# A change to a kernel

A Trainium2 kernel in raw Bass. Each change is traced through the code before it is run; then its result is given, and at the end why.

## The inputs

From the reference program:

~~~python
D_MODEL = 1024
BATCH = 1
SEQ = 1024
DEPTH = 1
D_MIX = D_MODEL
D_RWKV = D_MIX // 2
D_CONV = D_MIX - D_RWKV
HEAD_DIM = 64
N_RWKV_HEADS = D_RWKV // HEAD_DIM
N_CONV_GROUPS = D_CONV // HEAD_DIM
W_LORA = 32
A_LORA = 32
V_LORA = 32
G_LORA = 96
CONV_WIDTH = 31
FFN_CONV_WIDTH = 3
D_FF = 2816
GLU_COLS = 2 * D_CONV
RWKV_COLS = 3 * D_RWKV + W_LORA + A_LORA + G_LORA
COLS_FIRST = GLU_COLS + RWKV_COLS
COLS_REST = COLS_FIRST + V_LORA
RMS_EPS = 1e-6
LN_EPS = 1e-5
GN_EPS = 64e-5
CHUNK = 64
N_META = 16
PAD = CHUNK - N_META
A_KDIM = 128
A_HEADS = D_MODEL // A_KDIM
A_FDIM = A_HEADS * A_KDIM
A_WIDTH = D_MODEL // 2
A_VDIM = A_WIDTH // A_HEADS
POOL_WINDOWS = (2, 4, 8, 16)
B_GROUPS = 4
B_WIDTH = D_MODEL // 2
B_GDIM = B_WIDTH // B_GROUPS
N_BRANCH = 2
SPLITS = (A_FDIM, 2 * A_FDIM, 2 * A_FDIM + A_WIDTH, 2 * A_FDIM + 2 * A_WIDTH,
          2 * A_FDIM + 2 * A_WIDTH + B_WIDTH, 2 * A_FDIM + 2 * A_WIDTH + B_WIDTH + D_MODEL)
CONV_W = 3
EPS = 1e-6
def setup_inputs(seed=0):
    out = dict(first_inputs(seed))
    for name, value in second_inputs(seed + 1).items():
        if name != "x":
            out[name + "_2"] = value
    return out
def setup_inputs(seed=0):
    import zlib
    import numpy as np
    out = dict(_drawn_inputs(seed))
    spreads = {}
    factors = {'decay_up': 3.453,
     'lnx_b': 8.0,
     'cconv_b': 4.359,
     'cln_b': 8.0,
     'ffn_conv_b': 6.46,
     'meta_tokens_2': 4.113,
     'lb_logits_2': 3.359,
     'norm1_g_2': 2.817,
     'b_f_2': 8.0,
     'head_norm_g_2': 5.998,
     'conv_b_2': 64.0,
     'pool_scale_2': 2.812,
     'norm2_g_2': 8.0}
    for name, (base, spread) in spreads.items():
        noise = np.random.default_rng([zlib.crc32(name.encode()), seed]).standard_normal(out[name].shape)
        drawn = base * np.exp(spread * noise) if base else spread * noise
        out[name] = __import__('jax').numpy.asarray(drawn.astype(out[name].dtype))
    for name, factor in factors.items():
        out[name] = (out[name] * factor).astype(out[name].dtype)
    return out
~~~

## The kernel

This version passes the check below. Parts that the changes do not touch are left out, as marked.

~~~python
import itertools
from collections import namedtuple
from contextlib import ExitStack
import concourse.bass as bass
from concourse import mybir
import numpy as np
ALU = mybir.AluOpType
ACT = mybir.ActivationFunctionType
AX = mybir.AxisListType
F32 = mybir.dt.float32
F32R = mybir.dt.float32r
P = 128
T = 1024
D = 1024
# ... lines 15 to 24 left out
H = 8
# ... lines 26 to 50 left out
PIECES, FIRST, ROWS = param_rows()
# ... lines 52 to 78 left out
class Made:
    def __init__(self, sem, names):
        self.sem, self.names, self.before, self.turn, self.next = sem, list(names), list(names), len(names), 0
    def order(self, names):
        self.before, self.names = self.names, list(names)
    def fill(self, eng, j, names):
        assert self.next == len(names)
        self.skip(eng, j, self.turn - len(names))
    def start(self, eng):
        eng.sem_inc(self.sem, self.turn)
    def skip(self, eng, j, n):
        eng.wait_ge(self.sem, (j + 1) * self.turn + self.next)
        eng.sem_inc(self.sem, n)
        self.next = (self.next + n) % self.turn
    def by(self, instruction, name):
        assert self.names[self.next] == name, (self.names[self.next], name)
        self.next = (self.next + 1) % self.turn
        instruction.then_inc(self.sem, 1)
    def wait(self, eng, j, name, back=0):
        names = self.before if back else self.names
        eng.wait_ge(self.sem, (j + 1 - back) * self.turn + names.index(name) + 1)
# ... lines 100 to 113 left out
class Scope:
    used = []
    def __init__(self, nc, tag, side="left", at=None):
        self.nc, self.tag, self.side, self.at, self.ctx = nc, tag, side, at, ExitStack()
# ... lines 118 to 121 left out
    def sb(self, name, shape, dt=F32):
        if self.at is None:
            return self.ctx.enter_context(self.nc.sbuf_tensor(f"{self.tag}_{name}", shape, dt, side=self.side))
# ... lines 125 to 127 left out
    def ps(self, name, shape, dt=F32):
        return self.ctx.enter_context(self.nc.psum_tensor(f"{self.tag}_{name}", shape, dt))
# ... lines 130 to 177 left out
def first_norm(nc, ins, consts, table, ident, turned, x_src, gain, hi, lo, col_mu, col_landed, following):
    with Scope(nc, "norm1", at=TOKENS1) as s:
# ... lines 180 to 222 left out
        def scalar(act):
            def statistics(i):
# ... lines 225 to 227 left out
                nc.scalar.activation(stds[:, i:i + 1], sums[:, i:i + 1], ACT.Sqrt, scale=1.0 / D,
                                     bias=eps[:]).then_inc(std_ready, 1)
# ... lines 230 to 244 left out
        def vector(dve):
# ... lines 246 to 251 left out
            def split(i):
                dve.wait_ge(hi_ready, i + 1)
                nc.vector.tensor_tensor(lo[:, :, columns(i)], turned[i % 2][:], hi[:, :, columns(i)].bitcast(F32),
                                        ALU.subtract).then_inc(lo_ready, 1)
# ... lines 256 to 297 left out
class Stream:
    def __init__(self, s, projected, spare):
        self.raw = s.sb("w_raw", [P, KD, P])
# ... lines 301 to 303 left out
        self.landed = [s.sem(f"w_landed{e}") for e in range(2)]
# ... lines 305 to 311 left out
    def load(self, sp, n, slot, src, first=False):
# ... lines 313 to 317 left out
    def split_hi(self, nc, act, n, turn, slot, m=P, first=False):
        act.wait_ge(self.landed[slot], 16 * (turn + 1))
        if not first:
            act.wait_ge(self.product_ready, n - 1)
        nc.scalar.activation(self.hi[:, slot, :, 0:m], self.raw_of(n, m), ACT.Copy).then_inc(
            self.hi_ready, 1)
    def split_lo(self, eng, tensor_tensor, n, slot, m=P):
        eng.wait_ge(self.hi_ready, n + 1)
        tensor_tensor(self.lo[:, slot, :, 0:m], self.raw_of(n, m),
                                self.hi[:, slot, :, 0:m], ALU.subtract).then_inc(self.lo_ready, 1)
# ... lines 328 to 335 left out
def first_projections(nc, ins, table, col_mu, col_landed, hi, lo, c, rkv, low, conv, projected, quarter0):
# ... lines 337 to 342 left out
    with Scope(nc, "proj1", at=WEIGHTS1) as s:
# ... lines 344 to 393 left out
        def scalar(act):
# ... lines 395 to 397 left out
            def shift(n):
# ... lines 399 to 405 left out
                nc.scalar.activation(shifted[0:m, 1:1 + T], flat[n % 2][0:m, :], ACT.Copy,
                                     scale=mu).then_inc(shifted_ready, 1)
            def seed(f):
                act.wait_ge(st.psum_free, 2 * f + 2)
                column, bias = FIRST["cconv_w"] + f, FIRST["cconv_b"] + f
                nc.scalar.activation(conv[:, f, :], c[:, f, 0:T], ACT.Identity, scale=table[:, column:column + 1],
                                     bias=table[:, bias:bias + 1]).then_inc(projected.seeded, 1)
# ... lines 413 to 428 left out
        def vector(dve):
            def split_lo(n):
                st.split_lo(dve, nc.vector.tensor_tensor, n, n % 2, rows(n))
            def shift(n):
                kind, j, m = order[n - GLU]
                dst = rkv[:, j, :] if kind == "rkv" else low[0:m, j, :]
                column = j if kind == "rkv" else 12 + j
# ... lines 436 to 444 left out
            taps = first_taps(nc, dve, table, c, conv, projected)
# ... lines 446 to 468 left out
def first_taps(nc, dve, table, c, conv, projected):
    todo = iter([(f, t) for f in range(4) for t in range(min(f, 1), CONVW)])
    def taps(n):
        for f, t in itertools.islice(todo, n):
            column = FIRST["cconv_w"] + 4 * t + f
            if t == 0:
                bias = FIRST["cconv_b"] + f
                nc.vector.tensor_scalar(conv[:, f, :], c[:, f, 0:T], table[:, column:column + 1],
                                        table[:, bias:bias + 1], ALU.mult, ALU.add).then_inc(projected.tapped, 1)
# ... lines 478 to 484 left out
RAWS = 3
EARLY = 4
# ... lines 487 to 521 left out
def early_wout_buffers(nc, w, hi, lo, rkv, conv):
    def at(offset, name, dt=F32R):
        return Scope(nc, "wout1", at=offset).sb(name, [P, D], dt)
    raw = [at(offset, f"raw{e}", F32) for e, offset in enumerate(WOUT1_SLOTS[2 * EARLY:])]
# ... lines 526 to 530 left out
def recurrence1(nc, ins, consts, table, ident, rkv, low, c, conv, projected, wout):
    place = quarter_pieces()
    CONSTS_LANDED = 16 * 8
    with Scope(nc, "rec1") as s:
# ... lines 535 to 553 left out
        slots = [WEIGHTS1 + n * KD * P * 4 for n in range(7)]
        lba, xt, lm1, xx, lm0, kk, tt = (at(slots[n]).sb(name, shape) for n, (name, shape) in enumerate((
# ... lines 556 to 658 left out
        def sync(sp):
# ... lines 660 to 667 left out
            for n, k in enumerate(WOUT1_ORDER[0:EARLY + RAWS]):
                if n >= RAWS:
                    sp.wait_ge(wout_lo_ready, n - RAWS + 1)
                sp.dma_start(wout.raw[n % RAWS][:], wout.w[k * P:(k + 1) * P, :]).then_inc(wout_landed[n % RAWS], 16)
# ... lines 672 to 713 left out
        def gpsimd(pool):
# ... lines 715 to 726 left out
            for n in range(EARLY):
                pool.wait_ge(wout_hi_ready, n + 1)
                pool.wait_ge(st_ready, 4 * (QUARTERS - 1) + n + 1)
                nc.gpsimd.tensor_tensor(wout.w_lo[n][:], wout.raw[n % RAWS][:], wout.w_hi[n][:], ALU.subtract).then_inc(
                    wout_lo_ready, 1)
        def scalar_pieces(act):
# ... lines 733 to 760 left out
            def key_scale(q):
# ... lines 762 to 766 left out
                for pair in range(PAIRS):
                    last = activation(kf[:, pair_cols(pair)], a[:, pair_cols(pair)], ACT.Identity, scale=col("k_a", pair),
                                      bias=keep[:, pair:pair + 1])
                last.then_inc(kat_ready, 1)
            def decays(q):
# ... lines 772 to 774 left out
                activation(p[:, :, 1:C1 + 1], by_chunk(cumt[:]), ACT.Exp, scale=-HALF_E).then_inc(p_ready, 1)
                activation(cumt[:], cumt[:], ACT.Exp, scale=HALF_E).then_inc(pinv_ready, 1)
# ... lines 777 to 783 left out
            def level_out(l, b, q):
                act.wait_ge(t_ready, 10 * q + 2 * (l - 1) + b + 1)
                activation(tt[:, blocks(b), :], by_chunk(lv[:, b, :]), ACT.Copy).then_inc(tt_ready, 1)
# ... lines 787 to 810 left out
            def result_std(q):
# ... lines 812 to 814 left out
                activation(y_std[:], bank("var", q)[0:16, 0:P], ACT.Sqrt, scale=1.0 / N, bias=gn_eps[0:16, :]).then_inc(
                    taken("var", q), 1)
            def gains(q):
                for h in range(2):
                    await_taken(act, f"yx{h}", q)
                    for pair in (2 * h, 2 * h + 1):
                        last = activation(sqd[:, pair_cols(pair)], sqd[:, pair_cols(pair)], ACT.Identity,
                                          scale=col("lnx_g", pair), bias=col("lnx_b", pair))
# ... lines 823 to 828 left out
            def conv_deviation():
                act.wait_ge(conv_var, 1)
                activation(y_std[:], sn[0:16, 0:P], ACT.Sqrt, scale=1.0 / DR, bias=ln_eps[0:16, :]).then_inc(conv_std, 1)
            def conv_activate(f):
                act.wait_ge(conv_scaled, f + 1)
                activation(conv[:, f, :], conv[:, f, :], ACT.Silu, scale=col("cln_g", f), bias=col("cln_b", f)).then_inc(
# ... lines 835 to 862 left out
        def scalar(act):
# ... lines 864 to 918 left out
            for c in range(4):
# ... lines 920 to 923 left out
                nc.scalar.activation(wout.w_hi[c][:], wout.raw[c % RAWS][:], ACT.Copy).then_inc(wout_hi_ready, 1)
# ... lines 925 to 1120 left out
        def vector(dve):
# ... lines 1122 to 1215 left out
            for c_ in range(4):
# ... lines 1217 to 1220 left out
                vec.tensor_tensor(wout.lo[:, k_, :], wout.sources[k_], wout.hi[:, k_, :].bitcast(F32),
                                  ALU.subtract).then_inc(src_lo_ready, 1)
# ... lines 1223 to 1568 left out
def project_and_norm(nc, tag, w, hi, lo, x, ident, gain, x_src, following, post_gain=None, x_dst=None,
# ... lines 1570 to 1575 left out
    with Scope(nc, tag, at=WOUT1_REST if early else STAGE) as s:
        if mixed:
# ... lines 1578 to 1580 left out
            raw = [raws.sb(f"raw{e}", [P, D]) for e in range(RAWS)]
            normed = Scope(nc, tag, at=WOUT2_NORMED).sb("normed", [P, 2, D])
            s.at = WOUT2_REST
        else:
            w_hi, w_lo = ([t[order.index(k)][:] for k in range(KD)] for t in (early.w_hi, early.w_lo))
            raw = early.raw
# ... lines 1587 to 1627 left out
        def split_weight(act, n):
# ... lines 1629 to 1632 left out
            nc.scalar.activation(w_hi[order[n]], raw[n % RAWS][:], ACT.Copy).then_inc(w_hi_ready, 1)
# ... lines 1634 to 1636 left out
        def sync(sp):
            if mixed:
                sp.wait_ge(mixed.o_lo_ready, KD // 2)
            for n in range(done + RAWS if early else 0, KD):
                if n >= RAWS:
                    sp.wait_ge(w_lo_ready, n - RAWS + 1 - done)
                sp.dma_start(raw[n % RAWS][:], w[order[n] * P:(order[n] + 1) * P, :]).then_inc(raw_landed[n % RAWS], 16)
# ... lines 1644 to 1671 left out
        def gpsimd(pool):
            for n in range(done, KD):
# ... lines 1674 to 1679 left out
                nc.gpsimd.tensor_tensor(w_lo[k], raw[n % RAWS][:], w_hi[k], ALU.subtract).then_inc(w_lo_ready, 1)
# ... lines 1681 to 1750 left out
        def scalar(act):
            def statistics(i, src, scratch, col, sums_sem, std_sem):
# ... lines 1753 to 1756 left out
                nc.scalar.activation(std[0:m, col:col + 1], sums[0:m, col:col + 1], ACT.Sqrt, scale=1.0 / D,
                                     bias=eps[0:m, :]).then_inc(std_sem, 1)
# ... lines 1759 to 1789 left out
        def vector(dve):
# ... lines 1791 to 1796 left out
            def split(i):
                dve.wait_ge(hi_ready, i + 1)
                vec.tensor_tensor(lo[:, :, columns(i)], turned_of(i)[:, :, 0:rows(i)], hi[:, :, columns(i)].bitcast(F32),
                                  ALU.subtract).then_inc(lo_ready, 1)
# ... lines 1801 to 1803 left out
            if early:
                for n, k in enumerate(order[done:]):
                    dve.wait_ge(src_hi_ready, n + 1)
                    vec.tensor_tensor(lo[:, k, :], early.sources[k], hi[:, k, :].bitcast(F32), ALU.subtract).then_inc(
# ... lines 1808 to 1851 left out
def feed_forward(nc, tag, ins, table, ident, hi, lo, f, second, post_gain, out_dst, x_src=None, gain=None, meta_src=None,
# ... lines 1853 to 1855 left out
    taps, bias = (FIRST["conv_w_2"], FIRST["conv_b_2"]) if second else (FIRST["ffn_conv_w"], FIRST["ffn_conv_b"])
    wide = F1 // P if second else 2 * F1 // P
    groups = F1 // P
    c0 = META if second else 0
    ctx = 2 if second else 0
    func = ACT.Silu if second else ACT.Gelu_apprx_tanh
    half = KD // 2
    DOWN = [f"down{t}" for t in range(2 * NT)]
# ... lines 1864 to 1876 stand in the diff
        low = Scope(nc, tag, at=LOW)
        r03 = slot.sb("r03", [P, 2, half, P])
        w03 = [slot.sb(f"w03{n}", [P, 2, half, P], F32R) for n in ("h", "l")]
        w12 = [low.sb(f"w12{n}", [P, 2, half, P], F32R) for n in ("h", "l")]
        r12 = low.sb("r12", [P, 2, half, P])
        S1_at = low.at
        S1 = low.sb("S1", [P, half, P])[:]
# ... lines 1884 to 1888 left out
        hid_hi, hid_lo = (s.sb(n, [P, 2, T], F32R) for n in ("hid_hi", "hid_lo"))
        y = s.sb("y", [P, 3 * SPAN] if second else [P, 2, T])
        ug, uu = s.sb("ug", [P, ctx + T]), s.sb("uu", [P, T])
# ... lines 1892 to 1894 left out
        R11, R12, R21, R22 = r03[:, 0], r03[:, 1], r12[:, 0], r12[:, 1]
        slots = [(w03[0][:, 0], w03[1][:, 0]), (w12[0][:, 0], w12[1][:, 0]), (w12[0][:, 1], w12[1][:, 1]),
                 (w03[0][:, 1], w03[1][:, 1])]
        y0 = y[:, 0:T] if second else y[:, 0, :]
        staged = uu[:] if second else y[:, 1, :]
# ... lines 1900 to 1905 left out
        d_raw, xbuf = room[:, 0:2, last_half], room[:, 2, last_half]
# ... lines 1907 to 1910 left out
        bank_b, bank_c = out[1][:, 0, :], out[0][:, 2 if second else 1, :]
# ... lines 1912 to 1947 left out
        landed = {n: s.sem(f"landed{n}") for n in ("11", "12", "21", "22")}
# ... lines 1949 to 1952 left out
        A = Made(s.sem("scalar_made"), act_names)
        V = Made(s.sem("vector_made"), dve_names)
        M = Made(s.sem("tensor_made"), pe_names)
        G = Made(s.sem("pool_made"), pool_names)
# ... lines 1957 to 1975 left out
        def orders(act_order, pool_order, pe_order, dve_order):
            for made, names in ((A, act_order), (G, pool_order), (M, pe_order), (V, dve_order)):
                made.order(names)
        def turns(eng, turn):
            orders(act_first, pool_first, pe_names, dve_names)
            orders(act_names, pool_names, pe_names, dve_names)
            turn(1, 1, True, first=True)
            orders(act_names, pool_names, pe_names, dve_names)
            turn(2, 0, True)
            with eng.Fori(0, (ALONE - 2) // 2) as h:
# ... lines 1986 to 1991 stand in the diff
        def new_columns(n):
            return slice(META + (n - 1) * P, META + n * P) if n else slice(0, META)
        def new_rows(n):
            return P if n else META
        def load_block(sp, g, name):
            c, k0, dst = {"11": (0, 0, R11), "12": (0, 512, R12), "21": (F1, 0, R21), "22": (F1, 512, R22)}[name]
            sp.dma_start(dst, up[k0:k0 + 512, bass.ds(g * P + c, P)].rearrange("(k p) m -> p k m", p=P)).then_inc(
                landed[name], 16)
# ... lines 2000 to 2009 left out
        def sync(sp):
            def turn(g, par, has_down, first=False, last=False):
# ... lines 2012 to 2015 left out
                if has_down:
                    G.wait(sp, j, "dlo")
                    sp.sem_inc(cleared, 1)
                    load_down(sp, g)
                if not last:
# ... lines 2021 to 2034 stand in the diff
            load_block(sp, 1, "11")
            load_block(sp, 1, "12")
            sp.wait_ge(plain_lo, 2)
            load_block(sp, 1, "21")
            load_block(sp, 1, "22")
            orders(act_first, pool_first, pe_names, dve_names)
            G.wait(sp, 0, "S4")
# ... lines 2042 to 2051 stand in the diff
            sp.wait_ge(last_lo_ready, 2)
            load_last(sp, LAST)
            M.wait(sp, j, "P4")
            if not second:
                sp.dma_start(meta, meta_src).then_inc(meta_landed, 16)
                sp.dma_start(gains, gain.broadcast_to((P, D))).then_inc(gains_landed, 16)
# ... lines 2058 to 2073 left out
        def plain_split_lo(pool, n):
# ... lines 2075 to 2078 left out
            w, raw = plain_operands(n)
            nc.gpsimd.tensor_tensor(w[1][:], raw[:], w[0][:], ALU.subtract).then_inc(plain_lo, 1)
# ... lines 2081 to 2100 left out
        def t_split_lo(eng, tensor_tensor, t, name, sem):
            eng.wait_ge(t_hi_ready, HI_ORDER.index((t, name)) + 1)
            tensor_tensor(t_part(t, name, 1), t_raw_of(t, name), t_part(t, name, 0).bitcast(F32), ALU.subtract).then_inc(
# ... lines 2104 to 2115 left out
        def token_sums(dve, t, src, names):
# ... lines 2117 to 2123 left out
            ways = {"T3a": (t3, b22, h12, ALU.subtract, None), "T3": (t3, t3, l12, ALU.subtract, "T3a"),
                    "T1a": (t1, b12, h11, ALU.subtract, None),
                    "T1": (t1, t1, l11, ALU.subtract, "T1a"), "T2": (t2, b22, t1, ALU.subtract, "T1"),
                    "T4a": (t4, h21, t2, ALU.subtract, "T2"), "T4": (t4, t4, l21, ALU.add, "T4a")}
# ... lines 2128 to 2137 left out
        def gpsimd(pool):
            tt = nc.gpsimd.tensor_tensor
            def split_lo(j, name, slot_, raw, back=0):
                A.wait(pool, j, f"hi_{name}")
                G.by(tt(slots[slot_][1], raw, slots[slot_][0], ALU.subtract), f"lo_{name}")
            def next_group(g, j):
                split_lo(j, "P2", 3, R12)
                pool.wait_ge(landed["21"], (g + 2) * 16)
                pool.wait_ge(landed["22"], (g + 2) * 16)
                G.by(tt(S1, R21, R22, ALU.add), "S1")
                pool.wait_ge(landed["11"], (g + 2) * 16)
                G.wait(pool, j, "S1")
                G.by(tt(R21, R11, R21, ALU.subtract), "S3")
                split_lo(j, "P1", 0, R11)
                G.wait(pool, j, "lo_P1")
# ... lines 2153 to 2170 stand in the diff
            plain_split_lo(pool, 1)
            for t, name in POOL_LO[4:7]:
                t_split_lo(pool, tt, t, name, t_pool_lo)
            pool.wait_ge(t_pool_lo, 7)
            orders(act_first, pool_first, pe_names, dve_names)
            G.start(pool)
            G.skip(pool, 0, 4)
            split_lo(0, "P1", 0, R11)
            for block in ("21", "22", "11"):
                pool.wait_ge(landed[block], 2 * 16)
            G.by(tt(S1, R21, R22, ALU.add), "S1")
            G.wait(pool, 0, "S1")
            G.by(tt(R21, R11, R21, ALU.subtract), "S3")
            G.by(tt(R11, S1, R11, ALU.subtract), "S2")
            split_lo(0, "P2", 3, R12)
            t_split_lo(pool, tt, 5, "T4", t_pool_lo)
            split_lo(0, "P6", 1, R11)
            split_lo(0, "P5", 2, S1)
            G.wait(pool, 0, "lo_P2")
            G.by(tt(R12, R12, R11, ALU.subtract), "S4")
            turns(pool, turn)
            for n in range(4):
                pool.wait_ge(last_hi_ready, n + 1)
                if n % 2:
                    tt(last_w[n][:, 1, :], r12_flat, last_w[n][:, 0, :], ALU.subtract).then_inc(last_lo_ready, 1)
                else:
                    tt(last_w[n][:, 1, :].rearrange("p (a b) -> p a b", a=2), d_raw,
                       last_w[n][:, 0, :].rearrange("p (a b) -> p a b", a=2), ALU.subtract).then_inc(last_lo_ready, 1)
# ... lines 2199 to 2228 left out
        def tensor(pe):
            def block_product(slot_, b, outs, fresh, columns=None):
                w = slots[slot_]
# ... lines 2232 to 2238 left out
            def gate_product(slot_, k0, fresh):
                if not second:
                    return block_product(slot_, b21 if k0 else b11, [bank_a], fresh)
                return block_product(slot_, (hi, lo), [out[0][:, 0, 0:258], out[0][:, 1, 0:256]], fresh,
# ... lines 2243 to 2245 left out
            def down_tile(par, t):
                i, h = t // 2, t % 2
                for part, (a, b) in enumerate(((hid_hi, d_hi), (hid_lo, d_hi), (hid_hi, d_lo))):
                    mm = nc.tensor.matmul(accs[t % len(accs)], a[:, par, i * P:(i + 1) * P], b[:, h, :],
                                          start=part == 0, stop=part == 2)
                return mm
            def turn(g, par, has_down, first=False, last=False):
# ... lines 2253 to 2259 stand in the diff
                        if first:
                            pe.wait_ge(plain_hid_lo, 1)
                        else:
                            V.wait(pe, j, "hid_lo")
                    for t in range(4 * chunk, 4 * chunk + 4):
                        if t >= len(accs):
                            V.wait(pe, j, f"down{t - len(accs)}")
                        elif t == 0:
                            V.wait(pe, j, DOWN[-1], back=1)
                        M.by(down_tile(1 - par, t), f"down{t}")
                G.wait(pe, j, "lo_P1", back=1)
                A.wait(pe, j, "c11", back=1)
                if first:
                    pe.wait_ge(plain_tap, 1)
                M.by(gate_product(0, 0, True), "P1")
                G.wait(pe, j, "lo_P6", back=1)
                V.wait(pe, j, "c21", back=1)
# ... lines 2277 to 2279 left out
                M.by(block_product(1, block_t(T2_), [bank_b], True), "P6")
                G.wait(pe, j, "lo_P5", back=1)
                V.wait(pe, j, "c12", back=1)
                if first:
                    wait_block(pe, "T1")
                M.by(block_product(2, block_t(T1), [bank_c], True), "P5")
                G.wait(pe, j, "lo_P2", back=1)
                A.wait(pe, j, "x")
                M.by(gate_product(3, half, False), "P2")
                downs(0)
                G.wait(pe, j, "lo_P7")
                V.wait(pe, j, "u2")
                if first:
# ... lines 2293 to 2308 stand in the diff
                        a_hi, a_lo = (hid_hi[:, k], hid_lo[:, k]) if k < 2 else (hid20[k - 2][:, 0], hid20[k - 2][:, 1])
                        w = last_w[k]
                        for part, (a, b) in enumerate(((a_hi, w[:, 0]), (a_lo, w[:, 0]), (a_hi, w[:, 1]))):
                            mm = nc.tensor.matmul(sums_at[i % len(sums_at)][:, h, :], a[:, i * P:(i + 1) * P],
                                                  b[:, 512 * h:512 * h + 512], start=k == 0 and part == 0,
                                                  stop=k == 3 and part == 2)
# ... lines 2315 to 2329 left out
            M.start(pe)
# ... lines 2331 to 2335 left out
            orders(act_first, pool_first, pe_names, dve_names)
            M.skip(pe, 0, len(pe_names))
            turns(pe, turn)
            j = turn_of(LAST)
            for k in range(4):
# ... lines 2341 to 2345 left out
                for i in range(2):
                    if k == 0 and second and i:
                        A.wait(pe, j, "c11")
                        V.wait(pe, j, "c12")
                    last_down(i, [k])
            if second:
                V.wait(pe, j, "c21")
# ... lines 2353 to 2370 left out
        def plain_split_hi(act, n):
            for name in (("21", "22") if n % 2 else ("11", "12")):
                act.wait_ge(landed[name], 16 * (n // 2 + 1))
            if n:
                act.wait_ge(t_pool_lo, 2)
            w, raw = plain_operands(n)
            nc.scalar.activation(w[0][:], raw[:], ACT.Copy).then_inc(plain_hi, 1)
        def first_hi(act):
            plain_split_hi(act, 0)
        def scalar(act):
            activation = nc.scalar.activation
            def column(g, at, e):
                return table[:, bass.ds(g + (at + e * (F1 // P)), 1)]
            def statistics(n, src, scratch, col, sums_sem, std_sem):
# ... lines 2385 to 2387 left out
                activation(std[0:m, col:col + 1], sums[0:m, col:col + 1], ACT.Sqrt, scale=1.0 / D,
                           bias=eps[0:m, :]).then_inc(std_sem, 1)
# ... lines 2390 to 2399 left out
            def plain_conv(n):
# ... lines 2401 to 2410 left out
                activation(dst, src, ACT.Identity, scale=column(g, taps + 2 * wide, e), bias=column(g, bias, e)).then_inc(
# ... lines 2412 to 2416 left out
            def plain_hidden_hi(g):
# ... lines 2418 to 2422 left out
                activation(hid_hi[:, g % 2, :], staged, ACT.Copy).then_inc(plain_hid_hi, 1)
# ... lines 2424 to 2433 left out
            def turn(g, par, has_down, first=False, last=False):
                j = turn_of(g)
                def split_hi(name, slot_, raw):
                    A.by(activation(slots[slot_][0], raw, ACT.Copy), f"hi_{name}")
                if has_down:
# ... lines 2439 to 2446 stand in the diff
                M.wait(act, j, "P1")
                G.wait(act, j, "S3", back=1)
                split_hi("P7", 0, R21)
                if first:
                    A.skip(act, j, 1)
                else:
                    V.wait(act, j, "hid")
                    M.wait(act, j, "P6")
                    dst = hid20[0][:, 0, :] if last else hid_hi[:, 1 - par, :]
                    A.by(activation(dst, staged, ACT.Copy), "hid_hi")
                M.wait(act, j, "P6")
                G.wait(act, j, "S4", back=1)
                split_hi("P3", 1, R12)
                M.wait(act, j, "P5")
                act.wait_ge(landed["22"], (g + 1) * 16)
                split_hi("P4", 2, R22)
                if last:
                    last_split(0)
                M.wait(act, j, "P2")
                V.wait(act, j, "tapgb", back=1)
                if first:
                    act.wait_ge(t_dve_lo, len(DVE_LO))
                if second:
                    activation(ug[:, 0:2], flat[0][:, 0:2], ACT.Copy)
# ... lines 2471 to 2508 stand in the diff
                t_split_hi(act, t, name)
            act.wait_ge(t_pool_lo, 6)
            t_split_hi(act, 4, "T4")
            plain_conv(0)
            for t, name in HI_ORDER[9:11]:
                t_split_hi(act, t, name)
            orders(act_first, pool_first, pe_names, dve_names)
            A.start(act)
            A.skip(act, 0, 7)
            for name, slot_, raw, block in (("P1", 0, R11, "11"), ("P2", 3, R12, "12")):
                act.wait_ge(landed[block], 2 * 16)
                act.wait_ge(plain_up, 1)
                A.by(activation(slots[slot_][0], raw, ACT.Copy), f"hi_{name}")
# ... lines 2522 to 2526 left out
            G.wait(act, 0, "S2")
            act.wait_ge(plain_up, 2)
            A.by(activation(slots[1][0], R11, ACT.Copy), "hi_P6")
            A.by(activation(slots[2][0], S1, ACT.Copy), "hi_P5")
            A.skip(act, 0, 2 if second else 3)
# ... lines 2532 to 2537 left out
            if not second:
                act.wait_ge(meta_landed, 16)
                V.wait(act, j, "tapgb")
                statistics(0, meta, ug[0:META, 0:D], 0, sums_ready, std_ready)
            act.wait_ge(last_hid, 1)
            activation(hid20[1][:, 0, :], staged, ACT.Copy).then_inc(last_hid_hi, 1)
# ... lines 2544 to 2566 left out
        def vector(dve):
            vec = nc.vector
            def column(g, at, e):
                return table[:, bass.ds(g + (at + e * (F1 // P)), 1)]
# ... lines 2571 to 2578 left out
            def scale(i):
# ... lines 2580 to 2594 left out
            def split_tile(n):
                dve.wait_ge(hi_ready, n + 1)
                cols = new_columns(n)
                vec.tensor_tensor(new_lo[:, :, cols], turned[(n + 1) % 2][:, :, 0:new_rows(n)], new_hi[:, :, cols].bitcast(F32),
                                  ALU.subtract).then_inc(lo_ready, 1)
            def plain_taps(n):
# ... lines 2601 to 2604 left out
                for back, at in ((1, taps + wide), (2, taps)):
                    if second:
                        last = vec.scalar_tensor_tensor(y3, out[0][:, :, 2 - back:2 - back + SPAN], column(g, at, e), y3,
                                                        ALU.mult, ALU.add)
                    else:
                        last = vec.scalar_tensor_tensor(y[:, e, back:T], flat[e][:, 0:T - back], column(g, at, e),
# ... lines 2611 to 2616 left out
            def plain_hidden(g):
                dve.wait_ge(plain_g, g + 1)
                if second:
# ... lines 2620 to 2623 left out
                    vec.tensor_tensor(staged[:, 0:at], flat[1][:, 0:at], y[:, 0:at], ALU.mult)
                    vec.tensor_tensor(staged[:, at:T], flat[1][:, at:T], y[:, 2 * SPAN:3 * SPAN], ALU.mult).then_inc(
# ... lines 2626 to 2628 left out
                else:
                    dve.wait_ge(plain_tap, 2 * g + 2)
                    vec.tensor_tensor(staged, staged, y[:, 0, :], ALU.mult).then_inc(plain_hid, 1)
            def plain_hidden_lo(g):
                dve.wait_ge(plain_hid_hi, g + 1)
                vec.tensor_tensor(hid_lo[:, g % 2, :], staged, hid_hi[:, g % 2, :].bitcast(F32), ALU.subtract).then_inc(
                    plain_hid_lo, 1)
            def add_down(t):
                dst = f[:, t // 2, (t % 2) * 512:(t % 2) * 512 + 512]
# ... lines 2638 to 2646 stand in the diff
                        V.by(add_down(t), f"down{t}")
                def tap(dst, src, e, back, name):
                    at = taps + (2 - back) * wide
                    if second:
                        V.by(vec.scalar_tensor_tensor(dst, src[:, 2 - back:2 - back + T], column(g, at, e), dst, ALU.mult,
                                                      ALU.add), name)
                    else:
                        V.by(vec.scalar_tensor_tensor(dst[:, back:T], src[:, 0:T - back], column(g, at, e), dst[:, back:T],
                                                      ALU.mult, ALU.add), name)
                if first:
                    V.skip(dve, j, 1)
                else:
                    A.wait(dve, j, "gelu", back=1)
                    V.wait(dve, j, "c21" if second else "tapub", back=1)
                    V.by(vec.tensor_tensor(staged, staged, y0, ALU.mult), "hid")
                M.wait(dve, j, "P6")
                A.wait(dve, j, "x")
                late = ug[:, ctx + 512:ctx + T]
                if first:
                    dve.wait_ge(t_dve_lo, len(DVE_LO))
                V.by(vec.tensor_tensor(late, bank_b, xbuf, ALU.add), "u2")
                if first:
                    V.skip(dve, j, 1)
                else:
                    A.wait(dve, j, "hid_hi")
# ... lines 2672 to 2690 stand in the diff
                downs(9, 10)
# ... lines 2692 to 2699 stand in the diff
                    tap(staged, uu, 1, 1, "tapua")
                downs(14)
                if not second:
# ... lines 2703 to 2708 stand in the diff
            V.skip(dve, 0, len(dve_names))
            for t, name in DVE_LO[0:4]:
                t_split_lo(dve, vec.tensor_tensor, t, name, t_dve_lo)
            plain_taps(0)
            token_sums(dve, 5, None, ("T4",))
            for t in (6, 7):
# ... lines 2715 to 2727 left out
            A.wait(dve, j, "gelu")
            V.wait(dve, j, "c21" if second else "tapub")
            vec.tensor_tensor(staged, staged, y0, ALU.mult).then_inc(last_hid, 1)
# ... lines 2731 to 2734 left out
            vec.tensor_tensor(hid20[1][:, 1, :], staged, hid20[1][:, 0, :].bitcast(F32), ALU.subtract).then_inc(
# ... lines 2736 to 2770 left out
UNITS = 4
UNIT = 2 * P
# ... lines 2773 to 2811 left out
def mixer2(nc, ins, consts, table, ident, hi, lo, proj, oa, ob, join, branch):
    w = ins["w_in_2"][0]
    place = mixer_pieces()
    slots = H * UNITS
# ... lines 2816 to 2818 left out
    with Scope(nc, "mix2", at=STAGE) as s:
        slot = Scope(nc, "mix2", at=SLOT)
        raw = slot.sb("raw", [P, KD, P])
        kt = s.sb("kt", [P, 2, 2, P])
        S = s.sb("S", [P, 2, N])
# ... lines 2824 to 2840 left out
        wide = UNIT + TAIL2
# ... lines 2842 to 2911 left out
        def load_raw(sp, n):
            blk = BLOCKS2[n]
            sp.dma_start(raw[:], w[:, blk * P:(blk + 1) * P].rearrange("(k p) m -> p k m", p=P)).then_inc(raw_landed, 16)
# ... lines 2915 to 2934 left out
        def gpsimd(pool):
            tt = nc.gpsimd.tensor_tensor
            def weight_lo(n):
                pool.wait_ge(hi_ready, n + 1)
                tt(w_lo[n % 2][:], raw[:], w_hi[n % 2][:], ALU.subtract).then_inc(lo_ready, 1)
            def distances(u, l):
# ... lines 2941 to 2953 left out
                tt(d4[:, :, 1, :], a4[:, :, 1, :], ref, ALU.subtract).then_inc(d_ready, 1)
# ... lines 2955 to 2981 left out
        def weight_hi(act, n):
# ... lines 2983 to 2986 left out
            nc.scalar.activation(w_hi[n % 2][:], raw[:], ACT.Copy).then_inc(hi_ready, 1)
        def first_hi(act):
            weight_hi(act, 0)
        def scalar(act):
# ... lines 2991 to 3032 left out
            def activate_head(h):
                await_block_taken(act, FS + h)
                await_block_taken(act, QS + h)
                activation(sf[:, h % 2, :], sf[:, h % 2, :], ACT.Sigmoid,
                           bias=table[:, FIRST["b_f_2"] + h:FIRST["b_f_2"] + h + 1])
# ... lines 3038 to 3095 left out
            def deviation(j):
# ... lines 3097 to 3099 left out
                activation(std[:], bank("sum", j)[0:16, 0:GROUP], ACT.Sqrt, scale=1.0 / N, bias=eps[0:16, :]).then_inc(
                    taken("sum", j), 1)
            def branch_weight():
                act.wait_ge(branch_landed, 32)
                activation(branch.w_hi[0][:], branch.raw[0][:], ACT.Copy).then_inc(branch_w_ready, 1)
# ... lines 3105 to 3181 left out
        def vector(dve):
# ... lines 3183 to 3188 left out
            def windows(g):
# ... lines 3190 to 3203 left out
                vec.scalar_tensor_tensor(diff[:, g % 2, :], src, 1.0 / 2 ** (g + 1), p, ALU.mult,
                                         ALU.subtract).then_inc(diff_ready, 1)
# ... lines 3206 to 3290 left out
            for i in range(2):
                vec.tensor_tensor(lower[:, 1 + i, :], logits[:, i, :], lower[:, 0, :], ALU.subtract).then_inc(prepared, 1)
# ... lines 3293 to 3532 left out
def branch_buffers(nc):
    def at(offset, name, shape, dt=F32):
        return Scope(nc, "branch", at=offset).sb(name, shape, dt)
    raw = [at(a, f"raw{e}", [P, KD, P]) for e, a in enumerate((108544, 182528))]
# ... lines 3537 to 3542 left out
def branches(nc, ins, buffers, proj, oa_full, mix_hi, mix_lo, s):
    w = [ins["w_branch_a_2"][0], ins["w_branch_b_2"][0]]
    raw, w_hi, w_lo, gates, oa, ob = buffers
# ... lines 3546 to 3571 left out
    def gpsimd(pool):
        for n in range(1, KD):
            e = n % 2
            pool.wait_ge(w_hi_ready, n)
            nc.gpsimd.tensor_tensor(w_lo[e][:], raw[e][:], w_hi[e][:], ALU.subtract).then_inc(w_lo_ready, 1)
# ... lines 3577 to 3592 left out
    def scalar(act, following):
        def weight_hi(n):
# ... lines 3595 to 3597 left out
            nc.scalar.activation(w_hi[n % 2][:], raw[n % 2][:], ACT.Copy).then_inc(w_hi_ready, 1)
# ... lines 3599 to 3614 left out
    def vector(dve):
        vec = nc.vector
        for n, (hi, lo, full) in enumerate(split):
            dve.wait_ge(o_hi_ready, n + 1)
            vec.tensor_tensor(lo, full, hi.bitcast(F32), ALU.subtract).then_inc(o_lo_ready, 1)
        for n in range(KD):
# ... lines 3621 to 3632 left out
            vec.tensor_tensor(mix_lo[:, n, :], gates[:, e, 0, :], mix_hi[:, n, :].bitcast(F32),
                              ALU.subtract).then_inc(mix_lo_ready, 1)
# ... lines 3635 to 3647 left out
        second = [blk2.sb(n, [P, KD, T2P], F32R)[:, :, 0:T2] for n in ("hi", "lo")]
# ... lines 3649 to 3720 left out
~~~

## The check

Each version is built for the chip and then run in the instruction-level simulator with its race detector on. The run must end, and the outputs must be finite and agree with the reference within bounds. A version can fail by a data race, a semaphore race, a deadlock, NaN or inf, wrong values, a read of memory that it has not written, or a refusal by the build. The simulator fills memory that was never written with NaN and refuses most reads of bytes that still belong to an earlier tile.

## Change 1, to the kernel above

~~~diff
--- before.py
+++ after.py
@@ -1864,13 +1864,21 @@
     CHUNKS = [DOWN[0:4], DOWN[4:8], DOWN[8:12], DOWN[12:16]]
     act_names = ["dhi", "x", "hi_P7", "hid_hi", "hi_P3", "hi_P4", "c11", "hi_P2", "hi_P1", "hi_P6", "convg", "gelu", "hi_P5"]
     pool_names = ["dlo", "lo_P7", "lo_P3", "lo_P4", "lo_P2", "S1", "S3", "lo_P1", "S2", "S4", "lo_P6", "lo_P5"]
-    dve_names = ["hid", "u2", "hid_lo"] + CHUNKS[0] + ["u3", "c22"] + CHUNKS[1] + ["c12", "down8", "tapga", "down9",
+    dve_names = ["hid", "u2", "hid_lo", "s5"] + CHUNKS[0] + ["c22"] + CHUNKS[1] + ["c12", "down8", "tapga", "down9",
                  "down10", "tapgb", "down11", "c21", "down12", "down13"]
     if second:
         dve_names += ["down14", "down15"]
     else:
         act_names += ["convu"]
         dve_names += ["tapua", "down14", "tapub", "down15"]
+    dve_alone = ["hid", "u2", "hid_lo", "lo_P3", "lo_P4", "s5", "c22", "c12", "c21", "tapga", "tapgb"]
+    act_alone = ["x", "hi_P7", "hid_hi", "hi_P3", "hi_P4", "c11", "hi_P2", "hi_P1", "convg", "hi_P6", "hi_P5"]
+    pool_alone = ["lo_P7", "S1", "S3", "lo_P1", "S2", "lo_P6", "lo_P5", "lo_P2", "S4"]
+    pe_alone = ["P1", "P6", "P5", "P2", "P7", "P3", "P4"]
+    if not second:
+        dve_alone += ["tapua", "tapub"]
+        act_alone += ["convu"]
+    act_alone += ["gelu"]
     pe_names = ["P1", "P6", "P5", "P2"] + CHUNKS[0] + ["P7"] + CHUNKS[1] + ["P3"] + CHUNKS[2] + ["P4"] + CHUNKS[3]
     with Scope(nc, tag, at=STAGE if second else STAGE1) as s:
         slot = Scope(nc, tag, at=SLOT)
@@ -1986,6 +1994,7 @@
                 turn(2 * h + 3, 1, True)
                 turn(2 * h + 4, 0, True)
             for g in range(ALONE + 1, groups):
+                orders(act_alone, pool_alone, pe_alone, dve_alone)
                 turn(g, g % 2, False, last=g == LAST)
         def turn_of(g):
             return g
@@ -2021,14 +2030,14 @@
                     G.wait(sp, j, "lo_P7")
                     sp.sem_inc(cleared, 1)
                     load_block(sp, g + 1, "21")
-                    G.wait(sp, j, "lo_P3")
+                    (G if has_down else V).wait(sp, j, "lo_P3")
                     sp.sem_inc(cleared, 1)
                     load_block(sp, g + 1, "12")
-                    G.wait(sp, j, "lo_P4")
+                    (G if has_down else V).wait(sp, j, "lo_P4")
                     sp.sem_inc(cleared, 1)
                     load_block(sp, g + 1, "22")
                     if not (isinstance(g, int) and g + 2 > LAST):
-                        G.wait(sp, j, "lo_P6")
+                        G.wait(sp, j, "lo_P6" if has_down else "S4")
                         sp.sem_inc(cleared, 1)
                         load_block(sp, g + 2, "11")
             sp.wait_ge(plain_lo, 1)
@@ -2042,10 +2051,10 @@
             load_block(sp, 2, "11")
             turns(sp, turn)
             j = turn_of(LAST)
-            G.wait(sp, j, "lo_P3")
+            V.wait(sp, j, "lo_P3")
             if following is not None:
                 following.first_load(sp)
-            G.wait(sp, j, "lo_P4")
+            V.wait(sp, j, "lo_P4")
             load_last(sp, LAST - 2)
             sp.wait_ge(last_lo_ready, 1)
             load_down(sp, LAST - 1)
@@ -2153,18 +2162,34 @@
                 G.by(tt(R11, S1, R11, ALU.subtract), "S2")
                 G.wait(pool, j, "S2")
                 G.by(tt(R12, R12, R11, ALU.subtract), "S4")
+            def next_group_alone(g, j):
+                pool.wait_ge(landed["21"], (g + 2) * 16)
+                pool.wait_ge(landed["22"], (g + 2) * 16)
+                G.by(tt(S1, R21, R22, ALU.add), "S1")
+                pool.wait_ge(landed["11"], (g + 2) * 16)
+                G.wait(pool, j, "S1")
+                G.by(tt(R21, R11, R21, ALU.subtract), "S3")
+                split_lo(j, "P1", 0, R11)
+                G.wait(pool, j, "lo_P1")
+                G.by(tt(R11, S1, R11, ALU.subtract), "S2")
+                split_lo(j, "P6", 1, R11)
+                split_lo(j, "P5", 2, S1)
+                split_lo(j, "P2", 3, R12)
+                G.wait(pool, j, "lo_P2")
+                G.by(tt(R12, R12, R11, ALU.subtract), "S4")
             def turn(g, par, has_down, first=False, last=False):
                 j = turn_of(g)
                 if has_down:
                     A.wait(pool, j, "dhi")
                     G.by(tt(d_lo, d_raw, d_hi, ALU.subtract), "dlo")
-                else:
-                    G.skip(pool, j, 1)
                 split_lo(j, "P7", 0, R21)
+                if not has_down:
+                    if not last:
+                        next_group_alone(g, j)
+                        G.fill(pool, j, pool_alone)
+                    return
                 split_lo(j, "P3", 1, R12)
                 split_lo(j, "P4", 2, R22)
-                if last:
-                    return
                 next_group(g, j)
                 split_lo(j, "P6", 1, R11)
                 split_lo(j, "P5", 2, S1)
@@ -2253,7 +2278,6 @@
                 j = turn_of(g)
                 def downs(chunk):
                     if not has_down:
-                        M.skip(pe, j, 4)
                         return
                     if chunk == 0:
                         G.wait(pe, j, "dlo")
@@ -2293,16 +2317,20 @@
                     wait_block(pe, "T3")
                 M.by(block_product(0, block_t(T3), [bank_b], False), "P7")
                 downs(1)
-                G.wait(pe, j, "lo_P3")
-                V.wait(pe, j, "c22")
+                if has_down:
+                    G.wait(pe, j, "lo_P3")
+                V.wait(pe, j, "s5")
                 M.by(block_product(1, b22, [bank_c], False), "P3")
                 downs(2)
-                G.wait(pe, j, "lo_P4")
-                V.wait(pe, j, "u3")
+                if has_down:
+                    G.wait(pe, j, "lo_P4")
+                V.wait(pe, j, "c22")
                 if first:
                     wait_block(pe, "T4")
                 M.by(block_product(2, block_t(T4), [bank_b], False), "P4")
                 downs(3)
+                if not has_down and not last:
+                    M.fill(pe, j, pe_alone)
             def last_down(i, ks):
                 for h in range(2):
                     for k in ks:
@@ -2439,8 +2467,6 @@
                     act.wait_ge(d_landed, g * 16)
                     M.wait(act, j, DOWN[-1], back=1)
                     A.by(activation(d_hi, d_raw, ACT.Copy), "dhi")
-                else:
-                    A.skip(act, j, 1)
                 M.wait(act, j, "P1")
                 V.wait(act, j, "c21", back=1)
                 A.by(activation(xbuf.rearrange("p (a b) -> p a b", a=2) if second else xbuf, a_main, ACT.Copy), "x")
@@ -2471,38 +2497,51 @@
                     A.by(activation(ug[:, 2:514].rearrange("p (a b) -> p a b", a=2), a_main, ACT.Copy), "c11")
                 else:
                     A.by(activation(ug[:, 0:512], a_main, ACT.Copy), "c11")
+                def convolve_gate():
+                    V.wait(act, j, "c12")
+                    V.wait(act, j, "hid")
+                    A.wait(act, j, "c11")
+                    A.by(activation(y0, ug[:, ctx:ctx + T], ACT.Identity, scale=column(g, taps + 2 * wide, 0),
+                                    bias=column(g, bias, 0)), "convg")
+                def activate():
+                    V.wait(act, j, "tapgb")
+                    A.by(activation(y0, y0, func), "gelu")
+                def convolve_up():
+                    if not second:
+                        V.wait(act, j, "c21")
+                        V.wait(act, j, "hid_lo")
+                        A.by(activation(staged, uu[:], ACT.Identity, scale=column(g, taps + 2 * wide, 1),
+                                        bias=column(g, bias, 1)), "convu")
                 if last:
-                    A.skip(act, j, 3)
                     last_split(1)
-                else:
-                    act.wait_ge(landed["12"], (g + 2) * 16)
-                    split_hi("P2", 3, R12)
-                    act.wait_ge(landed["11"], (g + 2) * 16)
-                    M.wait(act, j, "P7")
-                    split_hi("P1", 0, R11)
-                    G.wait(act, j, "S2")
-                    M.wait(act, j, "P3")
-                    split_hi("P6", 1, R11)
-                V.wait(act, j, "c12")
-                V.wait(act, j, "hid")
-                A.wait(act, j, "c11")
-                A.by(activation(y0, ug[:, ctx:ctx + T], ACT.Identity, scale=column(g, taps + 2 * wide, 0),
-                                bias=column(g, bias, 0)), "convg")
-                V.wait(act, j, "tapgb")
-                A.by(activation(y0, y0, func), "gelu")
-                if last:
-                    A.skip(act, j, 1)
+                    A.skip(act, j, 2)
+                    convolve_gate()
+                    A.skip(act, j, 2)
                     M.wait(act, j, "P7")
                     last_split(2)
-                else:
-                    G.wait(act, j, "S1")
-                    M.wait(act, j, "P4")
-                    split_hi("P5", 2, S1)
-                if not second:
-                    V.wait(act, j, "c21")
-                    V.wait(act, j, "hid_lo")
-                    A.by(activation(staged, uu[:], ACT.Identity, scale=column(g, taps + 2 * wide, 1),
-                                    bias=column(g, bias, 1)), "convu")
+                    convolve_up()
+                    activate()
+                    return
+                act.wait_ge(landed["12"], (g + 2) * 16)
+                split_hi("P2", 3, R12)
+                act.wait_ge(landed["11"], (g + 2) * 16)
+                M.wait(act, j, "P7")
+                split_hi("P1", 0, R11)
+                if not has_down:
+                    convolve_gate()
+                G.wait(act, j, "S2")
+                M.wait(act, j, "P3")
+                split_hi("P6", 1, R11)
+                if has_down:
+                    convolve_gate()
+                    activate()
+                G.wait(act, j, "S1")
+                M.wait(act, j, "P4")
+                split_hi("P5", 2, S1)
+                convolve_up()
+                if not has_down:
+                    activate()
+                    A.fill(act, j, act_alone)
             for t, name in HI_ORDER[4:6]:
                 t_split_hi(act, t, name)
             for t, name in HI_ORDER[6:8]:
@@ -2638,9 +2677,14 @@
                 return vec.tensor_tensor(dst, accs[t % len(accs)], dst, ALU.add)
             def turn(g, par, has_down, first=False, last=False):
                 j = turn_of(g)
+                def alone_lo(name, slot_, raw):
+                    A.wait(dve, j, f"hi_{name}")
+                    V.by(vec.tensor_tensor(slots[slot_][1], raw, slots[slot_][0].bitcast(F32), ALU.subtract), f"lo_{name}")
+                def sum_21():
+                    M.wait(dve, j, "P4")
+                    V.by(vec.tensor_tensor(uu[:, 0:512], bank_b, xbuf, ALU.add), "c21")
                 def downs(*ts):
                     if not has_down:
-                        V.skip(dve, j, len(ts))
                         return
                     for t in ts:
                         M.wait(dve, j, f"down{t}")
@@ -2672,19 +2716,25 @@
                     hh, hl = ((hid20[0][:, 0, :], hid20[0][:, 1, :]) if last else
                               (hid_hi[:, 1 - par, :], hid_lo[:, 1 - par, :]))
                     V.by(vec.tensor_tensor(hl, staged, hh.bitcast(F32), ALU.subtract), "hid_lo")
-                downs(0, 1, 2, 3)
-                M.wait(dve, j, "P7")
+                if not has_down:
+                    alone_lo("P3", 1, R12)
+                    alone_lo("P4", 2, R22)
+                M.wait(dve, j, "P5")
                 if second and first:
                     dve.wait_ge(plain_hid_lo, 1)
                     dve.wait_ge(plain_hid_hi, 1)
                 elif second:
                     V.wait(dve, j, "hid_lo")
-                V.by(vec.tensor_tensor(uu[:, 512:T], bank_b, xbuf, ALU.add), "u3")
-                V.wait(dve, j, "u3")
-                V.by(vec.tensor_tensor(uu[:, 512:T], bank_c, uu[:, 512:T], ALU.add), "c22")
+                V.by(vec.tensor_tensor(uu[:, 512:T], bank_c, xbuf, ALU.add), "s5")
+                downs(0, 1, 2, 3)
+                M.wait(dve, j, "P7")
+                V.wait(dve, j, "s5")
+                V.by(vec.tensor_tensor(uu[:, 512:T], bank_b, uu[:, 512:T], ALU.add), "c22")
                 downs(4, 5, 6, 7)
                 M.wait(dve, j, "P3")
                 V.by(vec.tensor_tensor(late, bank_c, late, ALU.add), "c12")
+                if not has_down:
+                    sum_21()
                 downs(8)
                 A.wait(dve, j, "convg")
                 tap(y0, ug, 0, 1, "tapga")
@@ -2692,8 +2742,8 @@
                 V.wait(dve, j, "tapga")
                 tap(y0, ug, 0, 2, "tapgb")
                 downs(11)
-                M.wait(dve, j, "P4")
-                V.by(vec.tensor_tensor(uu[:, 0:512], bank_b, xbuf, ALU.add), "c21")
+                if has_down:
+                    sum_21()
                 downs(12, 13)
                 if not second:
                     A.wait(dve, j, "convu")
@@ -2703,6 +2753,8 @@
                     V.wait(dve, j, "tapua")
                     tap(staged, uu, 1, 2, "tapub")
                 downs(15)
+                if not has_down and not last:
+                    V.fill(dve, j, dve_alone)
             vec.memset(eps[:], RMS_EPS).then_inc(eps_ready, 1)
             V.start(dve)
             orders(act_first, pool_first, pe_names, dve_names)
~~~

### Trace

1. Hunks in order.
   - Name lists: `u3` becomes `s5`, placed before CHUNKS[0]. New `dve_alone`, `act_alone`, `pool_alone` and `pe_alone` lists.
   - `turns`: each turn without a down product calls `orders(...alone)`.
   - SP turn: `lo_P3` and `lo_P4` are waited on V when alone. The block "11" load waits for `S4`.
   - SP tail: `lo_P3` and `lo_P4` are waited on V before `following.first_load` and `load_last(sp, LAST - 2)`.
   - Pool: `next_group_alone`. When alone, the pool keeps `lo_P7` and drops `lo_P3`/`lo_P4`.
   - PE: the skip is removed, the P3 and P4 waits change, and a fill is added.
   - ACT: the convolutions and `gelu` are reordered, with skips in the last turn.
   - DVE: `alone_lo` for P3 and P4, `s5`, `c22` from bank_b, an earlier `c21`, and a fill.

2. Do the name lists match emission, given that `by` asserts each name?
   - Pool alone emits lo_P7, S1, S3, lo_P1, S2, lo_P6, lo_P5, lo_P2, S4. That is 9 of turn 12, so fill adds 3.
   - PE alone emits P1, P6, P5, P2, P7, P3, P4. That is 7 of 23, so fill adds 16.
   - ACT alone emits x, hi_P7, hid_hi, hi_P3, hi_P4, c11, hi_P2, hi_P1, convg, hi_P6, hi_P5, (convu), gelu. That is 13 of 14, or 12 of 13 in the second call.
   - ACT in the last turn: skip 2 covers hi_P2 and hi_P1, and the next skip 2 covers hi_P6 and hi_P5, so convg sits at its index.
   - DVE alone emits hid, u2, hid_lo, lo_P3, lo_P4, s5, c22, c12, c21, tapga, tapgb, (tapua, tapub). This matches.
   - With a down product, DVE emits s5, down0-3, c22, down4-7, c12 and so on, matching `dve_names`.

   The assertions hold.

3. Do `back=1` waits index the right list? At the first alone turn `before` is the old list, and later it is the alone list. The names used with `back=1` there (S3, S4, c21, tapgb, lo_P1, c11, lo_P6, lo_P5, c12, lo_P2, gelu, tapub) exist in both. `fill` runs through `skip`, which waits `(j + 1) * self.turn + self.next` before adding, so no wait can be met by a different increment.

4. Is the arithmetic kept? Formerly u3 = bank_b(P6+P7) + x and c22 = bank_c(P5) + u3. Now s5 = bank_c(P5) + x and c22 = bank_b(P6+P7) + s5. The sum is the same.
   - P3 accumulates into bank_c only after `V.wait(pe, j, "s5")`.
   - P4 accumulates into bank_b only after `V.wait(pe, j, "c22")`.
   - P7 waits for `u2`.
   - `M.wait(dve, j, "P5")` precedes the bank_c read.

   No PE write into a bank is left unordered with a DVE read of that bank here.

5. Are `uu`, `xbuf` and `ug` safe?
   - When `staged` is `uu`, `s5` waits for hid_lo, or for the plain semaphores in the first turn.
   - `xbuf` is rewritten only after c21 of the previous turn, and c21 follows u2 and s5 on V.
   - In the second call c21 now precedes tapgb, so could u2 overwrite `ug` early? `A.wait(dve, j, "gelu", back=1)` closes it, since gelu waits for tapgb.

6. Is there a deadlock in an alone turn? hi_P4 needs P5, and lo_P4 and s5 follow. P7 needs lo_P7 and u2, c22 needs P7, P3 needs s5, c12 needs P3, convg needs c12, hi_P6 needs S2 and P3, P4 needs c22, and hi_P5 needs P4. Then lo_P5, lo_P2, S4 follow. S1 needs block "22", loaded after V's lo_P4. tapgb follows convg, convu follows c21, and gelu comes last. No cycle appears.

7. Are the slots ready for PE? P3 reads slot 1, whose low half comes from DVE lo_P3, and `s5` lies after it on V. P4 reads slot 2, lo_P4 precedes c22. P7 still waits for `lo_P7` on G.

8. Are raw blocks free before reload in ordinary alone turns?
   - "21" waits for `G.wait(sp, j, "lo_P7")`.
   - "12" waits for V's lo_P3.
   - "22" waits for V's lo_P4.
   - "11" waits for S4, which follows lo_P6 in `pool_alone`.

   Each reader of each block is covered.

9. The last turn is different: the SP wait on lo_P7 lies inside `if not last:`, so it is absent. The tail is `V.wait(sp, j, "lo_P3")`, the optional first load, `V.wait(sp, j, "lo_P4")`, `load_last(sp, LAST - 2)`. Which raw buffer does that load fill?
   - `load_last`'s body is left out.
   - The pool splits n = 1 and 3 from `r12_flat`, and n = 0 and 2 from `d_raw`.
   - `load_down(sp, LAST - 1)` waits `last_lo_ready` 1, so it refills d_raw after n = 0.
   - `load_last(sp, LAST)` waits 2, so it refills r12 after n = 1.
   - Hence LAST - 2 is n = 1, into r12. The r12 tile has 2*4*128 = 1024 columns, which are R21 and R22 together.

10. Who still reads R21 in the last turn? ACT's hi_P7 does, before hi_P4, so V's lo_P4 covers it. The pool does as well: `split_lo(j, "P7", 0, R21)`. Formerly lo_P3 and lo_P4 followed lo_P7 on the pool, so `G.wait(sp, j, "lo_P4")` covered it. Does V's lo_P4 imply G's lo_P7?
    - DVE up to lo_P4 waits for gelu and V values of the previous turn, then P6, x, hid_hi, hi_P3 and hi_P4.
    - ACT up to hi_P4 waits for P1, c21 back, S3 back, hid, P6, S4 back, P5 and landed 22.
    - PE up to P5 waits only on previous-turn values.
    - The first PE wait for this turn's lo_P7 is before P7, and neither lo_P3 nor lo_P4 depends on P7.

    No printed chain orders lo_P7 before the DMA. The Trainium skill's architecture overview says the engines run in parallel and synchronize only through semaphores, so DVE's progress says nothing of the pool's read.

11. Could another line close it? The following load adds no printed wait on G. Lines 2012 to 2015 come before the turn's loads, and the bodies of the tail's load helpers are unseen. A hidden wait there is possible but nothing printed shows it. The first load's bytes in r03 are better covered: S4 of the previous turn reaches V's lo_P3 through hi_P3, and lo_P6 precedes S4 on the pool.

12. Weighing: names, counts, banks, values and progress all hold. The one open place is the DMA write of r12 at LAST against the pool's read of R21 for lo_P7. In simulated time the read may well finish first, so values could stay right, but a race detector would report the missing order. The forecast is a data race, with the unseen `load_last` body as the main doubt.

Verdict before the run: it fails with a data race (chance of passing: 14 in 100).

### Result

The version failed with a data race.

~~~text
RaceCondition: Single-core race (core 0)
WRITE(ffn1_r12_7134) without proper synchronization with prior op READ(ffn1_r12_7134) which is Pool instruction #329, but this WRITE is only synchronized with Pool instructions through #328. The current op is SDMA packets on HWDGE queue of SP (qSPDynamicHW) engines 0,1,2,3,4,5,6,7,8,9,10,11,12,13,14,15 (#196 on engine 0).
Prior Instruction I-7819 :  PL TensorTensor wait:S[ffn1_scalar_made]>=310 out=[dt.float32r@ffn1_w03l_7131_set:[[1024, 128], [1, 512]]] in=[dt.float32@ffn1_r12_7134_set:[[1024, 128], [1, 512]], dt.float32r@ffn1_w03h_7130_set:[[1024, 128], [1, 512]]] op=AluOpType.subtract  update:S[ffn1_pool_made]++1
Current Instruction I-7392 :  SP DMACopy wait:S[ffn1_vector_made]>=599 out=[dt.float32@ffn1_r12_7134_set:[[1024, 128], [1, 1024]]] in=[dt.float32@ffn_down_set+2490368:[[1024, 128], [1, 1024]]] queue=qSPDynamicHW mode=Copy oob_is_err=True cce_op=AluOpType.bypass single_packet=False ant_dge_precooked=True  update:S[ffn1_last_landed]+=16
~~~

## Trying a fix

Step 10 found it. In the message, `vector_made` >= 599 is 22 * 27 + 5, V's `lo_P4` at LAST; Pool #329, waiting for `scalar_made` >= 310 = 22 * 14 + 2, is `lo_P7`. A G wait on `lo_P7` before the tail loads gives the missing order; `pool_alone` holds that name.

~~~diff
--- before.py
+++ after.py
@@ -2052,4 +2052,5 @@
             turns(sp, turn)
             j = turn_of(LAST)
+            G.wait(sp, j, "lo_P7")
             V.wait(sp, j, "lo_P3")
             if following is not None:
~~~

SP now waits for the pool's last read of R21 before either tail load, as the old waits on G implied. The count is the first of turn LAST and the pool adds nothing to G after it, so no increment can race. `lo_P7` needs only `hi_P7`, which needs no tail load, so no cycle arises. The doubt left is a second fault in the unprinted `last_split` and `last_w` placements that this race hid. Chance of passing: 83 in 100.

The patched version passed the check.

The patched version passed, so the run confirms that the missing order was the one on `lo_P7`; it was not run on a chip. The patch cures the fault. Standing before `following.first_load(sp)`, the wait also holds back that load, whose target is left out; the message asked for order only before `load_last(sp, LAST - 2)`. It gives up any overlap of the first load with `lo_P7`, and keeps the whole change.

## Why change 1 failed

The rule that decides the case is from the Trainium skill's architecture overview: engines synchronize only through semaphores, so a count that DVE raises says nothing of a Pool read on which it does not depend. Before the change `G.wait(sp, j, "lo_P4")` protected these lines, because `lo_P7` precedes `lo_P4` on the same Pool count. A chip could therefore overwrite R21 while Pool reads it and corrupt P7's low part; not run.

The trace in hindsight. Step 10 decided it, by asking whether V's `lo_P4` implies G's `lo_P7` and finding no chain. The turn lengths 12, 23, 14 and 13 and the fills recount correctly.

Step 9 inferred the target from Pool's raw operands and the semaphore counts because the body of `load_last` is left out; the message confirms it, with `ffn1_r12_7134` written over 1024 columns. It also settles the hidden wait doubted in step 11: the DMA is synchronized with Pool only through #328. Step 11's placing of the first load in r03 rested on unprinted lines.

The patched version differs from the failing one by one wait. Its pass settles the checker's view of the names, counts and progress in steps 2 to 8. Step 12's remark that values might stay right is not run.

To carry over. When work moves from one engine to another and a buffer-reuse wait moves with it, list the earlier reads and writes on the old engine which that wait had covered through its cumulative count. Check the last turn separately, where the waits inside the loop body may be skipped.
